# A change to a kernel

A Trainium2 kernel in raw Bass. Each change is traced through the code before it is run; then its result is given, and at the end why.

## The inputs

From the reference program:

~~~python
D_MODEL = 1024
BATCH = 1
SEQ = 256
DEPTH = 1
PLE_DIM = 256
D_POOL = 512
POOL_WINDOWS = (2, 4, 8, 16)
N_POOL_GROUPS = len(POOL_WINDOWS)
POOL_GROUP = D_POOL // N_POOL_GROUPS
D_ATTN = D_MODEL - D_POOL
N_HEADS = 8
HEAD_DIM = D_ATTN // N_HEADS
MOBA_BLOCK = 256
MOBA_TOPK = 3
Q_CHUNK = 32
NUM_BUCKETS = 32
MAX_DISTANCE = 128
D_FF = 2816
CONV_WIDTH = 3
EPS = 1e-6
D_IN = D_POOL + 3 * D_ATTN
DEPTH_2 = 2
N_MEM = 256
N_MIXERS = 3
HEAD_DIM_2 = 64
MIX_HEADS = 12
MIX_WIDTH = MIX_HEADS * HEAD_DIM_2
XA_HEADS = 4
XA_WIDTH = XA_HEADS * HEAD_DIM_2
OUT_IN = MIX_WIDTH + XA_WIDTH
ROPE_THETA = 500000.0
ROT_DIM = HEAD_DIM_2 // 4
LN_EPS = 1e-5
RMS_EPS = 1e-6
DEEPNORM_ALPHA = (2.0 * DEPTH_2) ** 0.25
DEEPNORM_BETA = (8.0 * DEPTH_2) ** -0.25
NSA_KV_HEADS = 4
NSA_GROUP = MIX_HEADS // NSA_KV_HEADS
NSA_KV_WIDTH = NSA_KV_HEADS * HEAD_DIM_2
CMP_LEN = 32
CMP_STRIDE = 16
CMP_HIDDEN = 128
SEL_BLOCK = 64
SEL_TOPK = 16
WINDOW = 512
NSA_QBLOCK = 32
MLA_Q_RANK = 256
def setup_inputs(seed=0):
    out = dict(first_inputs(seed))
    for name, value in second_inputs(seed + 1).items():
        if name != "x":
            out[name + "_2"] = value
    return out
def setup_inputs(seed=0):
    import zlib
    import numpy as np
    out = dict(_drawn_inputs(seed))
    spreads = {}
    factors = {'conv_b': 3.584,
     'nsa_cmp_pe_2': 6.227,
     'mla_q_norm_2': 8.0,
     'mla_kv_norm_2': 8.0,
     'moe_b_grp_2': 6.314,
     'moe_b_exp_2': 8.0}
    for name, (base, spread) in spreads.items():
        noise = np.random.default_rng([zlib.crc32(name.encode()), seed]).standard_normal(out[name].shape)
        drawn = base * np.exp(spread * noise) if base else spread * noise
        out[name] = __import__('jax').numpy.asarray(drawn.astype(out[name].dtype))
    for name, factor in factors.items():
        out[name] = (out[name] * factor).astype(out[name].dtype)
    return out
~~~

## The kernel

This version passes the check below. Parts that the changes do not touch are left out, as marked.

~~~python
from contextlib import ExitStack
import numpy as np
import concourse.bass as bass
from concourse import mybir
F32 = mybir.dt.float32
F32R = mybir.dt.float32r
I32 = mybir.dt.int32
ALU = mybir.AluOpType
ACT = mybir.ActivationFunctionType
AX = mybir.AxisListType
T, D = 256, 1024
KC = 8
# ... lines 13 to 16 left out
CAP = 64
# ... lines 18 to 28 left out
def constants():
# ... lines 30 to 56 left out
    return np.ascontiguousarray(np.concatenate(
        [ident, causal, np.ascontiguousarray(cok).reshape(128, 30), row,
         (p < np.arange(128)[None, :]).astype(np.float32), np.ones((128, 128), np.float32),
         np.broadcast_to(np.arange(CAP, dtype=np.float32) - 1000.0, (128, CAP)),
         np.concatenate([np.eye(CAP)] * 2)], axis=1), np.float32), onehot
C_ID, C_MASK, C_COK, C_INV, C_CNT, C_RANK, C_UP, C_ONE, C_IOTA = 0, 128, 384, 414, 438, 502, 506, 634, 762
C_TWO = C_IOTA + CAP
C_ALL = C_TWO + CAP
# ... lines 65 to 72 left out
        self.psum, self.full_sem, self.evac_sem = psum, full, evac
# ... lines 74 to 120 left out
def build(nc, ins, out, const, onehot, scratch):
    ctx = ExitStack()
    with ctx:
# ... lines 124 to 160 left out
        psum = [ctx.enter_context(nc.psum_tensor(f"ps{i}", [128, 512], F32)) for i in range(8)]
# ... lines 162 to 170 left out
        with ExitStack() as same:
            hTr, yTr = (same.enter_context(nc.sbuf_tensor(n, [128, KC, T], F32R)) for n in ("hTr", "yTr"))
# ... lines 173 to 255 left out
        y_parts = [yTr[:, 4 * i:4 * i + 4, :].rearrange("p c t -> p (c t)") for i in range(2)]
# ... lines 257 to 264 left out
        turned, middle = ring[:, 0:512], ring[:, 512:1024]
# ... lines 266 to 317 left out
        slot_gate = sm(8)
# ... lines 319 to 397 left out
        def half_number(kind, p, ee, ab):
            return 4 * BLOCKS.index((kind, p)) + 2 * ab + ee
        def half_source(i, n):
            (kind, p), ab, ee = BLOCKS[n // 4], n // 2 % 2, n % 2
            w = ins[{"g": "moe_w_gate_2", "u": "moe_w_up_2", "d": "moe_w_down_2"}[kind]][i, 2 * p + ee]
# ... lines 403 to 422 left out
        def half_view(i, kind, p, ee, ab):
            a = halves[i][half_number(kind, p, ee, ab) % NHALF]
            return a.rearrange("p (c n) -> p c n", n=1024 if kind == "d" and p < 7 else 512)
        def down_view(i, p, ee, f, hf):
            if p == 7:
                return half_view(i, "d", p, ee, hf)[:, f, :]
            return half_view(i, "d", p, ee, f // 2)[:, f % 2, hf * 512:hf * 512 + 512]
# ... lines 430 to 540 left out
                j.update(J=count, q0=tiles[-1], todo=[(q, s) for q, sp in enumerate(j["S"]) for s in range(sp[2] // 128)])
                tiles.append(tiles[-1] + len(j["S"]))
# ... lines 543 to 551 left out
        def sync_program(e):
# ... lines 553 to 614 left out
            e.wait_ge(*B.full("h2b", 1))
            e.dma_start(pin, ins["p"][0, 0].rearrange("(t p) d -> p t d", p=128)).then_inc(s_p, 16)
            for i in range(2):
                for w, name in enumerate(("ln_g_2", "ln_b_2")):
                    e.dma_start(lncols[:, i, w, :].rearrange("p (j c) -> p j c", c=NEAR),
                                ins[name][i, 0].rearrange("(j p c) -> p j c", p=128, c=NEAR)).then_inc(s_ln, 16)
            for name in names[names.index("up3"):names.index("oa1") + 1]:
                load(name)
            def expert_half(i, n):
                src = half_source(i, n)
                dst = halves[i][n % NHALF]
                if len(src.shape) == 3:
                    dst = dst.rearrange("p (j n) -> p j n", j=src.shape[1])
                e.dma_start(dst, src).then_inc(s_wh[n % NHALF], 16)
            def expert_loads(i, held, after):
                s = s_m[i]
                for n in range(NHALF):
                    if i == 0 and n == 1:
                        e.wait_ge(*B.full("qt", 2))
                    elif i == 0 and n == 2:
                        e.wait_ge(*consumed(held[0]))
                    elif i == 0 and n == 4:
                        e.wait_ge(*B.full("pt", 5))
                    elif i == 0 and n == 9:
                        e.wait_ge(*consumed(held[1]))
                    elif i == 1 and n in (1, 3):
                        e.wait_ge(*consumed(held[n // 2]))
                    elif i == 1 and n == 5:
                        e.wait_ge(*B.full("mt5", 1))
                    if n == 5:
                        e.wait_ge(s_pv, (40, 72)[i])
                    elif n == 8:
                        e.wait_ge(s_pv, (48, 80)[i])
                    elif n == 11:
                        e.wait_ge(*consumed(held[2]))
                    elif n == 13:
                        e.wait_ge(s_pc, 2 * units[name_of[held[2]]]["pieces"][1])
                    elif n == 18:
                        e.wait_ge(*B.full(f"lg{i}1", 0))
                    expert_half(i, n)
# ... lines 655 to 661 stand in the diff
                    expert_half(i, n)
                if after:
                    e.wait_ge(s["wf"], last_use(11, 12))
                    load(after[2], False)
                    e.wait_ge(s["wf"], last_use(2, 3))
                    load(after[0], False)
                    e.wait_ge(s["wf"], last_use(9, 10))
                    load(after[1], False)
                e.br(f"rest{i}_sp")
                nc.switch_bb(f"rest{i}_sp", before[i])
            expert_loads(0, ("n5", "oa0", "oa1"), ("m0", "m1", "ob0"))
            for name in ("uq", "ukv", "ob1"):
                load(name)
            expert_loads(1, ("uq", "ukv", "ob1"), ())
            e.wait_ge(s_x[0], 7)
            e.dma_start(out[0, 0:128, :], x[:, 0, :]).then_inc(s_out, 16)
            for hf in range(2):
                e.wait_ge(s_x[1], 7 + hf)
                e.dma_start(out[0, 128:256, hf * 512:hf * 512 + 512], x[:, 1, hf * 512:hf * 512 + 512]).then_inc(s_out, 16)
            e.wait_ge(s_out, 48)
            e.br("end_sp")
            for i in range(2):
                nc.switch_bb(f"many{i}_sp", before[i])
                s, after = s_m[i], (("m0", "m1", "ob0"), ())[i]
                for n in range(NHALF, 96):
                    kind, p = BLOCKS[(n - NHALF) // 4]
                    if kind == "d":
                        e.wait_ge(s["dn"], 2 * p + 2)
                    else:
                        e.wait_ge(s["uf"], 8 * p + 8)
                    expert_half(i, n)
                if after:
                    e.wait_ge(s["dn"], 16)
                    for name in after:
                        load(name, False)
                e.br(f"rest{i}_sp")
            nc.switch_bb("end_sp", before[1])
        def tensor_program(e):
            before = {}
            def claim(stage, i):
# ... lines 702 to 1030 left out
                for q in range(4):
                    h, t = 2 * c + q // 2, q % 2
                    ins_ = e.transpose(bk[0:NCMP, q * 128:q * 128 + 128], pc3[t][:, h, :], ident)
                ins_.then_inc(B.sem_full("pt", c))
            await_empty("ks", "kw", "xq", "xh", "cc1")
            attention(1)
            await_empty("o1")
            out_proj("oa", (yTr, hTr), first_piece("oa0"))
            def experts(i):
                s = s_m[i]
                e.wait_ge(B.evac_sem[4], settled[f"moe{i}"][4])
                for t, hf in ((0, 0), (0, 1), (1, 0), (1, 1)):
                    if t and hf:
                        keep_on(psum[4], 1)
                    e.wait_ge(*B.empty(("oa", "ob")[i], 2 * hf + t))
                    bk = claim(f"xr{i}{t}", hf)
                    for q in range(NEAR):
                        ins_ = e.transpose(bk[:, q * 128:q * 128 + 128], z[:, t, 512 * hf + q:512 * hf + 512:NEAR], ident)
                    ins_.then_inc(B.sem_full(f"xr{i}{t}", hf))
                for t in range(2):
                    bk = claim(f"lg{i}{t}", 0)
                    for hf in range(2):
                        e.wait_ge(*B.empty(f"xr{i}{t}", hf))
                        for k in range(4 * hf, 4 * hf + 4):
                            ins_ = e.matmul(bk[:, 0:20], xT[:, k, t * 128:t * 128 + 128], wge[:, i, k, :],
                                            start=(k == 0), stop=(k == KC - 1))
                    ins_.then_inc(B.sem_full(f"lg{i}{t}", 0))
                bk = claim(f"ct{i}", 0)
                keep_on(psum[4], 4)
                e.wait_ge(s_sel, i + 1)
                up, one = cst[:, C_UP:C_UP + 128], cst[:, C_ONE:C_ONE + 128]
                for col, m, l, t, first, last in ((0, 128, up, 0, True, True), (16, 128, one, 0, True, False),
                                                  (16, 128, up, 1, False, True), (32, 1, one[:, 0:1], 0, True, False),
                                                  (32, 1, one[:, 0:1], 1, False, True)):
                    ins_ = e.matmul(bk[0:m, col:col + 16], l, pick[:, t, :, :].rearrange("p g j -> p (g j)"),
                                    start=first, stop=last)
                ins_.then_inc(B.sem_full(f"ct{i}", 0))
                keep_on(psum[4], 3)
                for b, d in enumerate(settled[f"moe{i}"]):
                    e.wait_ge(B.evac_sem[b], d)
# ... lines 1071 to 1077 stand in the diff
                e.sem_inc(s_join, 1)
                e.br(f"rest{i}_pe")
                nc.switch_bb(f"rest{i}_pe", before[i])
            def few_tokens(i, s):
                def gather(m, hf):
                    if m == 0:
                        e.wait_ge(s_pos, i + 1)
                        e.wait_ge(s_xh, 4 * i + 2 * hf + 2)
                    elif hf == 0:
                        e.wait_ge(s["pl"], m)
                        e.wait_ge(s["y0"], 2 * (2 * m - 1))
                        e.wait_ge(s["y1"], 2 * (2 * m - 1))
                    else:
                        e.wait_ge(s["xa"], 2 * m + 1)
                        e.wait_ge(s["xb"], 2 * m + 1)
                    for part in (x_hi, x_lo):
                        if m == 0 and part is x_lo:
                            e.wait_ge(s_xl, 4 * i + 2 * hf + 2)
                        for b in range(2):
                            for c in range(2):
                                for t in range(2):
                                    ins_ = e.matmul(gathered(m, hf, b)[:, c * 256:c * 256 + 256],
                                                    x_block(t, 4 * hf + 2 * b + c, part), one_hots[:, t, :],
                                                    start=(part is x_hi and c == 0 and t == 0),
                                                    stop=(part is x_lo and c == 1 and t == 1), skip_group_check=True)
                            if part is x_lo:
                                ins_.then_inc(s["ga"])
                def project(kind, p, bank):
                    if kind == "g" and p:
                        e.wait_ge(s["bb"], p)
                        e.wait_ge(s["gv"], 2 * p)
                    for ab in range(2):
                        e.wait_ge(s["xa"], 2 * (p // 2) + ab + 1)
                        e.wait_ge(s["xb"], 2 * (p // 2) + ab + 1)
                        for ee in range(2):
                            e.wait_ge(*half_loaded(i, half_number(kind, p, ee, ab)))
                        for c in range(4):
                            for ee in range(2):
                                k = 4 * ab + c
                                o = p % 2 * 128 + ee * 64
                                ins_ = e.matmul(bank[64 * ee:64 * ee + 64, :], xg[:, k, o:o + 64],
                                                half_view(i, kind, p, ee, ab)[:, c, :], start=(k == 0), stop=(k == 7))
                        ins_.then_inc(s["wf"])
                def slots_of(p):
                    e.wait_ge(s["sl"], p + 1)
                    e.wait_ge(s_gate, i + 1)
                    table = [one_hots[:, t, p % 2 * 128:p % 2 * 128 + 128].bitcast(F32) for t in range(2)]
                    for t in range(2):
                        e.transpose(psum[0][:, t * 128:t * 128 + 128], table[t], ident)
                    for t in range(2):
                        ins_ = e.matmul(psum[0][:, 256:258], table[t], gate[:, t, 2 * p:2 * p + 2],
                                        start=(t == 0), stop=(t == 1))
                    ins_.then_inc(s["wb"])
                def down(p):
                    e.wait_ge(s["ht"], p + 1)
                    e.wait_ge(s["xa"], 2 * min(4, (p + 1) // 2 + 1))
                    e.wait_ge(s["xb"], 2 * min(4, (p + 1) // 2 + 1))
                    for part in range(2):
                        for ee in range(2):
                            e.wait_ge(*half_loaded(i, half_number("d", p, ee, part)))
                        if p < 7:
                            blocks = [(f, hf, 0, 512) for f in (2 * part, 2 * part + 1) for hf in range(2)]
                        else:
                            blocks = [(f, part, c, w) for c, w in last_columns(part) for f in range(4)]
                        for f, hf, c, w in blocks:
                            for ee in range(2):
                                o = f * 128 + ee * 64
                                ins_ = e.matmul(psum[2 + hf][64 * ee:64 * ee + 64, c:c + w], turned[:, o:o + 64],
                                                down_view(i, p, ee, f, hf)[:, c:c + w], start=(f == 0), stop=(f == 3))
                            if p == 7 and f == 3 and c + w < 512:
                                ins_.then_inc(s["mo"])
                        ins_.then_inc(s["wf"])
                def last_scatter():
                    e.wait_ge(s["bb"], 8)
                    done = 14
                    for hf in range(2):
                        for c, w in last_columns(hf):
                            done += 1
                            e.wait_ge(s["y0"], done)
                            e.wait_ge(s["y1"], done)
                            for t in range(2):
# ... lines 1159 to 1165 stand in the diff
                    for hf in range(2):
                        e.wait_ge(s["y0"], 2 * p + hf + 1)
                        e.wait_ge(s["y1"], 2 * p + hf + 1)
                        for t in range(2):
                            for part in range(2):
                                ins_ = e.matmul(psum[4 + 2 * t + hf][:, :], hots[:, p % 2, t * 128:t * 128 + 128],
                                                y_parts[part][:, hf * 512:hf * 512 + 512], start=(p == 0 and part == 0),
                                                stop=(p == 7 and part == 1))
                        ins_.then_inc(s["sc"])
                gather(0, 0)
                gather(0, 1)
                keep_on(psum[1], 2)
                for p in range(8):
                    if p:
                        e.wait_ge(s["sl"], p)
                    project("g", p, psum[0])
                    if p:
                        down(p - 1)
                        slots_of(p)
                        e.wait_ge(s["ht"], p)
                    project("u", p, psum[1])
                    if p == 0:
                        slots_of(p)
                    if p in (1, 3, 5):
                        gather(p // 2 + 1, 0)
                    if p:
                        scatter(p - 1)
                    if p in (1, 3, 5):
                        gather(p // 2 + 1, 1)
                    e.wait_ge(s["hm"], p + 1)
                    for f in range(4):
                        ins_ = e.transpose(psum[1][:, f * 128:f * 128 + 128], middle[:, hidden_rows(p, f)], ident)
                    ins_.then_inc(s["tf"])
                down(7)
                last_scatter()
            def many_tokens(i, s):
                for b in range(4):
                    e.wait_ge(s["yx"], b % 2 + 1)
                    for q in range(4):
                        ins_ = e.transpose(psum[4 + b][:, q * 128:q * 128 + 128],
                                           x[:, b % 2, b // 2 * 512 + q:b // 2 * 512 + 512:NEAR], ident)
# ... lines 1207 to 1224 left out
                for ex in range(16):
                    p, ee = ex // 2, ex % 2
                    for kind in "gu":
                        for ab in range(2):
                            e.wait_ge(*half_loaded(i, half_number(kind, p, ee, ab)))
# ... lines 1230 to 1235 left out
                    for f in range(4):
# ... lines 1237 to 1240 left out
                        for gv in range(2):
                            for c in range(KC):
                                wv = half_view(i, "gu"[gv], p, ee, c // 4)
# ... lines 1244 to 1321 left out
            for i in range(2):
                nc.switch_bb(f"many{i}_pe", before[i])
# ... lines 1324 to 1327 left out
                e.br(f"rest{i}_pe")
            nc.switch_bb("end_pe", before[1])
        def vector_program(e):
# ... lines 1331 to 1713 left out
                e.wait_ge(s_xh, 4 * i + 2 * j + t + 1)
                e.scalar_tensor_tensor(as_rows(x_lo[:, t, :])[:, :, m], by_rows(half), rstd[:, t:t + 1],
                                       as_rows(x_hi[:, t, :])[:, :, m].bitcast(F32), ALU.mult,
                                       ALU.subtract).then_inc(s_xl)
            def experts(i):
                s = s_m[i]
                oh4 = ohg.unsqueeze(3).broadcast_to([128, 2, 4, 4])
                for t in range(2):
                    e.wait_ge(*B.full(f"lg{i}{t}", 0))
                    e.scalar_tensor_tensor(scores[:, 5 * t:5 * t + 5, 3:7],
                                           B.ap(f"lg{i}{t}", 0)[:, 0:20].rearrange("p (g j) -> p g j", j=4), rstd[:, t:t + 1],
                                           shift[:, t, :].rearrange("p (g j) -> p g j", j=4), ALU.mult,
                                           ALU.add).then_inc(B.sem_empty(f"lg{i}{t}", 0))
                for t in range(2):
                    e.wait_ge(*B.empty(f"lg{i}{t}", 0))
                score = scores[:, :, 3:7]
                own.step(e.tensor_tensor(beaten[:, :, :, 0:3], rivals(0), score.unsqueeze(3).broadcast_to([128, 10, 4, 3]),
                                         ALU.is_ge))
                own.step(e.tensor_tensor(beaten[:, :, :, 3:6], rivals(4), score.unsqueeze(3).broadcast_to([128, 10, 4, 3]),
                                         ALU.is_gt))
                settle()
                own.step(e.tensor_reduce(tmp_all[:, 240:280], beaten.rearrange("p g j d -> p (g j) d"), AX.X, ALU.add))
                settle()
                own.step(e.tensor_scalar(ohg, place[:, :, 0, :], 1.0, None, ALU.is_lt))
                settle()
                e.scalar_tensor_tensor(pick, place[:, :, 1:5, :], 2.0, oh4, ALU.is_lt, ALU.mult).then_inc(s_sel)
                low_part(i, 0, 0)
                b = B.ap(f"ct{i}", 0)
                e.wait_ge(*B.full(f"ct{i}", 0))
                own.step(e.tensor_reduce(most, b[0:1, 32:48], AX.X, ALU.max))
                settle()
                e.tensor_copy(most_i, most).then_inc(s_most)
                e.scalar_tensor_tensor(pos, pick.rearrange("p t g j -> p (t g j)"), -1000.0, b[:, 0:32],
                                       ALU.mult, ALU.add).then_inc(B.sem_empty(f"ct{i}", 0))
                e.wait_ge(*B.empty(f"ct{i}", 0))
                places(0).then_inc(s_pos)
                low_part(i, 0, 1)
                for t in range(2):
                    low_part(i, 1, t)
                e.wait_ge(s_most, i + 1)
# ... lines 1754 to 1760 stand in the diff
                e.drain()
                e.sem_inc(s_join, 1)
                e.br(f"rest{i}_dve")
                nc.switch_bb(f"rest{i}_dve", before[i])
            iota = cst[:, C_IOTA:C_IOTA + CAP]
            def places(m):
                return e.tensor_tensor(one_hots[:, :, :].rearrange("p t (e s) -> p t e s", e=4),
                                       iota.unsqueeze(1).unsqueeze(1).broadcast_to([128, 2, 4, CAP]),
                                       pos.rearrange("p (t e) -> p t e", t=2)[:, :, 4 * m:4 * m + 4].unsqueeze(3)
                                       .broadcast_to([128, 2, 4, CAP]), ALU.is_equal)
            def gates(i):
                own.step(e.tensor_reduce(gmax, scores[:, :, 3:7], AX.X, ALU.max))
                settle()
                e.tensor_tensor(soft, scores[:, :, 3:7], gmax.unsqueeze(2).broadcast_to([128, 10, 4]), ALU.subtract).then_inc(s_gx)
                e.wait_ge(s_sel, i + 1)
                e.wait_ge(s_gw, i + 1)
                weights = soft.rearrange("p (t g) j -> p t g j", t=2)
                own.step(e.tensor_reduce(gs, weights[:, :, 0, :], AX.X, ALU.add))
                own.step(e.tensor_tensor(gate.rearrange("p t (g j) -> p t g j", g=4), weights[:, :, 1:5, :], pick, ALU.mult))
                settle()
                own.step(e.tensor_reduce(m1, gate, AX.X, ALU.add))
                settle()
                own.step(e.tensor_tensor(m1, m1, gs, ALU.mult))
                settle()
                own.step(e.reciprocal(m2, m1))
                settle()
                e.tensor_tensor(gate, gate, m2.unsqueeze(2).broadcast_to([128, 2, 16]), ALU.mult).then_inc(s_gate)
            def residual(i, scale):
                e.wait_ge(s_r, 32 * (i + 1))
                for t in range(2):
                    if scale:
                        ins_ = e.scalar_tensor_tensor(x[:, t, :], x[:, t, :], rstd[:, t:t + 1], z[:, 0, :], ALU.mult, ALU.mult)
                    else:
                        ins_ = e.tensor_tensor(x[:, t, :], x[:, t, :], z[:, 0, :], ALU.mult)
                    own.step(ins_)
                settle()
                for t in range(2):
                    own.step(e.tensor_tensor(x[:, t, :], x[:, t, :], z[:, 1, :], ALU.add))
                settle()
            def finish_experts(i, full):
                for t, hf in ((0, 0), (1, 0), (0, 1)):
                    add_stats(f"mo{i}", 2 * t + hf, t, hf, full(hf))
                rooted = variance(0)
                add_stats(f"mo{i}", 3, 1, 1, full(1))
                rooted = rooted, variance(1)
                for t in range(2):
                    layer_norm(t, 3 + i, rooted[t])
            def few_tokens(i, s):
                def keep_slots(p):
                    e.wait_ge(s["wb"], p + 1)
                    if p >= 2:
                        e.wait_ge(s["sc"], 2 * (p - 2) + 2)
                    e.tensor_copy(hots[:, p % 2, :], psum[0][:, 0:256]).then_inc(s["bb"])
                    for ee in range(2):
                        e.tensor_copy(slot_gate[64 * ee:64 * ee + 64, p:p + 1],
                                      psum[0][64 * ee:64 * ee + 64, 256 + ee:257 + ee]).then_inc(s["gv"])
                def keep(m, hf):
                    e.wait_ge(s["ga"], 4 * m + 2 * hf + 2)
                    if m:
                        e.wait_ge(s["wf"], block_done("u", 2 * m - 1))
                    for c in range(2):
                        k = 4 * hf + 2 + c
                        ins_ = e.tensor_scalar(xg[:, k, :], gathered(m, hf, 1)[:, c * 256:c * 256 + 256], lncols[:, i, 0, k:k + 1],
                                               lncols[:, i, 1, k:k + 1], ALU.mult, ALU.add)
                    ins_.then_inc(s["xb"])
                def keep_down(p):
                    e.wait_ge(s["gv"], 2 * p + 2)
                    for hf in range(2):
                        part = slice(hf * 512, hf * 512 + 512)
                        e.wait_ge(s["y0"], 2 * p + hf + 1)
                        e.scalar_tensor_tensor(y_parts[1][:, part], psum[2 + hf][:, :], slot_gate[:, p:p + 1],
                                               y_parts[0][:, part].bitcast(F32), ALU.mult,
                                               ALU.subtract).then_inc(s["y1"])
                def last_down():
                    e.wait_ge(s["gv"], 16)
                    done = 14
                    for hf in range(2):
                        for c, w in last_columns(hf):
                            done += 1
                            part = slice(hf * 512 + c, hf * 512 + c + w)
                            e.wait_ge(s["y0"], done)
                            e.scalar_tensor_tensor(y_parts[1][:, part], psum[2 + hf][:, c:c + w], slot_gate[:, 7:8],
                                                   y_parts[0][:, part].bitcast(F32), ALU.mult,
                                                   ALU.subtract).then_inc(s["y1"])
                keep(0, 0)
                keep(0, 1)
                gates(i)
                for p in range(8):
                    if p:
                        keep_slots(p)
                        if p in (1, 3, 5):
                            e.wait_ge(s["ga"], 4 * (p // 2) + 4)
                            places(p // 2 + 1).then_inc(s["pl"])
                        keep_down(p - 1)
                    e.wait_ge(s["sl"], p + 1)
                    e.wait_ge(s["wf"], block_done("u", p))
                    e.tensor_tensor(middle, middle, psum[1][:, :], ALU.mult).then_inc(s["hm"])
                    if p == 0:
                        keep_slots(0)
                    if p in (1, 3, 5):
                        for hf in range(2):
                            keep(p // 2 + 1, hf)
                    if p == 6:
                        residual(i, True)
                last_down()
            def many_tokens(i, s):
                gates(i)
                for t in range(2):
                    e.tensor_scalar(x[:, t, :], x[:, t, :], rstd[:, t:t + 1], None, ALU.mult).then_inc(s["yx"])
                for b in range(4):
                    e.wait_ge(s["xa"], b + 1)
                    for q in range(4):
                        k = b // 2 * 4 + q
                        ins_ = e.tensor_scalar(xT_all[:, k, b % 2 * 128:b % 2 * 128 + 128], psum[4 + b][:, q * 128:q * 128 + 128],
                                               lncols[:, i, 0, k:k + 1], lncols[:, i, 1, k:k + 1], ALU.mult, ALU.add)
                    ins_.then_inc(s["xb"])
                e.wait_ge(s["gh"], 1)
                e.tensor_copy(gT[0:16, :], psum[0][0:16, 0:256]).then_inc(s["mo"])
                for n in range(64):
                    e.wait_ge(s["ua"], n + 1)
                    tm = tms[n % 3]
                    e.tensor_tensor(tm, tm, psum[1 + n % 3][:, 256:512], ALU.mult).then_inc(s["uv"])
                e.wait_ge(s["yx"], 2)
                residual(i, False)
            experts(0)
# ... lines 1886 to 1944 left out
            for i in range(2):
                nc.switch_bb(f"many{i}_dve", before[i])
# ... lines 1947 to 1953 left out
                e.br(f"rest{i}_dve")
            nc.switch_bb("end_dve", before[1])
        def scalar_program(e):
# ... lines 1957 to 1960 left out
            def evac(stage, i, dst, src, scale=None, full=None):
# ... lines 1962 to 1964 left out
                else:
                    e.mul(dst, src, scale).then_inc(B.sem_empty(stage, i))
            def high(stage, i, dst, src, scale=None, full=None):
# ... lines 1968 to 1970 left out
                else:
                    e.mul(dst, src, scale).then_inc(s_hi)
# ... lines 1973 to 2143 left out
            keys("ks", ksT)
            cast(p0 + 6, p0 + 7)
            hidden(0)
            cast(p0 + 7, p0 + 8)
            first_row(6, 4, 420, p0 + 3)
            hidden(1)
            for i in (0, 2):
                evac("qt", i, qT2[:, 2 * i:2 * i + 2, :], B.ap("qt", i)[:, :].rearrange("p (c t) -> p c t", c=2), -0.125)
            for kv in range(2):
                evac(f"cc{kv}", 0, kcm[kv][0:NCMP, :, :], B.ap(f"cc{kv}", 0)[0:NCMP, 0:256].rearrange("p (h d) -> p h d", h=4))
            for i in (6, 7):
                e.wait_ge(*B.empty("n", i))
            e.activation(sgt, pjB[:, :, 2304 - PJ_B:2340 - PJ_B], ACT.Sigmoid).then_inc(s_sgt)
            p0 = first_piece("n3")
            cast(p0 + 4, p0 + 7)
            first_row(8, 3, 512, p0 + 3)
            for t in range(2):
                e.wait_ge(s_csx, t + 1)
                e.activation(pc3[t], pc3[t], ACT.Exp).then_inc(s_cse)
            evac("xh", 0, xqT[:, 1, :], B.ap("xh", 0)[:, 0:256], -0.125, used(first_piece("n5"), 1))
            keys("kw", kwT)
            evac("xq", 0, xqT[:, 0, :], B.ap("xq", 0)[:, 0:256], -0.125)
            for c in (0, 2, 4):
                evac("pt", c, PcT2[c][0:NCMP, :, :], B.ap("pt", c)[0:NCMP, :].rearrange("p (h t) -> p h t", h=2))
            attention(1, 0)
            p0 = first_piece("oa0")
            cast(p0 + 2, p0 + 8)
            def experts(i):
                s = s_m[i]
                for t in range(2):
                    for c in range(2):
                        evac(f"xr{i}{t}", c, xT[:, 4 * c:4 * c + 4, t * 128:t * 128 + 128],
                             B.ap(f"xr{i}{t}", c)[:, :].rearrange("p (c t) -> p c t", c=4))
                for j in range(2):
                    for t in range(2):
                        m, half = slice(128 * j, 128 * j + 128), x[:, t, 512 * j:512 * j + 512]
                        if j == 0:
                            e.wait_ge(s_x[t], 4 + 2 * i)
                            e.wait_ge(s_rstd, 9 + 6 * i + t)
                        e.mul(as_rows(x_hi[:, t, :])[:, :, m], by_rows(half), rstd[:, t:t + 1]).then_inc(s_xh)
# ... lines 2184 to 2190 stand in the diff
                e.sem_inc(s_join, 1)
                e.br(f"rest{i}_act")
                nc.switch_bb(f"rest{i}_act", before[i])
            def few_tokens(i, s):
                def keep(m, hf):
                    e.wait_ge(s["ga"], 4 * m + 2 * hf + 1)
                    if m:
                        e.wait_ge(s["wf"], block_done("u", 2 * m - 1))
                    for c in range(2):
                        k = 4 * hf + c
                        ins_ = e.activation(xg[:, k, :], gathered(m, hf, 0)[:, c * 256:c * 256 + 256], ACT.Identity,
                                            bias=lncols[:, i, 1, k:k + 1], scale=lncols[:, i, 0, k:k + 1])
                    ins_.then_inc(s["xa"])
                def keep_down(p):
                    e.wait_ge(s["gv"], 2 * p + 2)
                    for hf in range(2):
                        e.wait_ge(s["wf"], block_done("d", p))
                        if p:
                            e.wait_ge(s["sc"], 2 * (p - 1) + hf + 1)
                        e.mul(y_parts[0][:, hf * 512:hf * 512 + 512], psum[2 + hf][:, :],
                              slot_gate[:, p:p + 1]).then_inc(s["y0"])
                def last_down():
                    e.wait_ge(s["gv"], 16)
                    for hf in range(2):
                        for c, w in last_columns(hf):
                            if hf and c == 0:
                                e.wait_ge(s["mo"], 1)
                            else:
                                e.wait_ge(s["wf"], block_done("d", 7) - (hf == 0))
                            e.wait_ge(s["sc"], 12 + hf + 1)
                            e.mul(y_parts[0][:, hf * 512 + c:hf * 512 + c + w], psum[2 + hf][:, c:c + w],
                                  slot_gate[:, 7:8]).then_inc(s["y0"])
                keep(0, 0)
                keep(0, 1)
                exponentials(i)
                for p in range(8):
                    e.wait_ge(s["wf"], block_done("g", p))
                    if p:
                        e.wait_ge(s["tf"], p)
                    e.activation(middle, psum[0][:, :], ACT.Silu).then_inc(s["sl"])
                    if p:
                        keep_down(p - 1)
                    if p in (1, 3, 5):
                        for hf in range(2):
                            keep(p // 2 + 1, hf)
                    e.wait_ge(s["tf"], p + 1)
                    if p:
                        e.wait_ge(s["wf"], block_done("d", p - 1))
                    e.copy(turned, psum[1][:, :]).then_inc(s["ht"])
                last_down()
            def exponentials(i):
                e.wait_ge(s_gx, i + 1)
                e.activation(soft, soft, ACT.Exp).then_inc(s_gw)
            def many_tokens(i, s):
                exponentials(i)
                for ex in range(16):
                    e.wait_ge(s["gh"], ex + 2)
                    if ex >= 2:
                        e.wait_ge(s["pl"], 4 * ex - 4)
                    e.copy(gbcs[ex % 2], psum[0][:, 0:256]).then_inc(s["y0"])
                    for f in range(4):
                        n = 4 * ex + f
                        e.wait_ge(s["uf"], n + 1)
                        if n >= 3:
                            e.wait_ge(s["pl"], n - 2)
                        e.activation(tms[n % 3], psum[1 + n % 3][:, 0:256], ACT.Silu).then_inc(s["ua"])
            experts(0)
            p0 = first_piece("m0")
            cast(p0, p0 + 2)
            for t in range(2):
                turned_high("x4", 2 * t, t, hTr)
            cast(p0 + 2, p0 + 4)
            cast(p0 + 4, p0 + 7)
            evac("m", 0, pm[:, 0, 0:416], B.ap("m", 0)[:, 0:416], None, used(p0 + 3, 0))
# ... lines 2265 to 2307 left out
            for i in range(2):
                nc.switch_bb(f"many{i}_act", before[i])
# ... lines 2310 to 2313 left out
                e.br(f"rest{i}_act")
            nc.switch_bb("end_act", before[1])
        def pool_program(e):
# ... lines 2317 to 2366 left out
                inverse_root(rstd[:, 2 + t:3 + t])
                inverse_root(rstd[:, t:t + 1])
            e.wait_ge(s_z, 4)
            gain(1, ins["g_ffn_post"][0])
            for j in range(NJ):
                e.wait_ge(s_h2h, j + 1)
                e.drain()
                e.tensor_tensor(h2l[:, j, :], gbs[j % 3], h2h[:, j, :].bitcast(F32), ALU.subtract).then_inc(s_h2)
            for t in range(2):
                inverse_root(rstd[:, 2 + t:3 + t])
            def norm_gains(i):
                for w, name in enumerate(("ln_g_2", "ln_b_2")):
                    e.dma_start(z[:, w, :], ins[name][i, 0].partition_broadcast(128)).then_inc(s_r, 16)
                gain(0, ins["ln_g_2"][i, 1])
                gain(1, ins["ln_b_2"][i, 1])
            e.wait_ge(s_x[1], 2)
            e.wait_ge(*B.empty("pe", 0))
            for kv in range(2):
                X = kvX[kv]
                e.drain()
                e.memset(X[:, 4, :], 0.0)
                e.drain()
                e.tensor_copy(X[:, 4, 0:32:2], peT[:, kv * 16:kv * 16 + 16]).then_inc(s_kcz)
                e.drain()
                e.memset(X[64:128, 0:4, T - 1:T], 0.0).then_inc(s_kcz)
            e.drain()
            e.memset(kcB, 0.0).then_inc(s_kcz)
            e.drain()
            e.memset(hs, 0.0).then_inc(s_kcz)
            for t in range(2):
                e.wait_ge(s_x[t], 3)
            for a in (0, 320):
                e.drain()
                e.memset(kcp[:, a:a + 64], 0.0).then_inc(s_kcz)
            attention(1)
            for t in range(2):
                inverse_root(rstd[:, t:t + 1])
            def experts(i):
                s = s_m[i]
                e.wait_ge(s_most, i + 1)
# ... lines 2407 to 2413 stand in the diff
                for t in range(2):
                    inverse_root(rstd[:, t:t + 1])
                e.drain()
                e.sem_inc(s_join, 1)
                e.br(f"rest{i}_pool")
                nc.switch_bb(f"rest{i}_pool", before[i])
            experts(0)
            p0 = first_piece("m0")
            phi, plo = (a[:, 0:piece[p0][2]] for a in pieces[p0 % 4])
            e.wait_ge(s_cast, p0 + 1)
            e.drain()
            e.tensor_tensor(plo, slot_of("m0")[:, 0:piece[p0][2]], phi.bitcast(F32), ALU.subtract).then_inc(s_cut)
            for n in range(2):
                inverse_root(rsm[:, n, :])
            e.wait_ge(s_mrope, 2)
            e.wait_ge(*used(first_piece("m1") + 3, 1))
            for part in range(3):
                for t in range(2):
                    if part == 2:
                        e.wait_ge(*B.full("mt1", 1))
                    e.drain()
                    e.tensor_copy(qks[1][part % 2][:, t, :, 64:96],
                                  pm[:, t, 384:416].unsqueeze(1).broadcast_to([128, 4, 32])).then_inc(s_kp)
            attention(2)
            for t in range(2):
                inverse_root(rstd[:, t:t + 1])
            experts(1)
            e.br("end_pool")
            for i in range(2):
                nc.switch_bb(f"many{i}_pool", before[i])
                s = s_m[i]
                root.n = at_branch[i]
                for n64 in range(64):
                    ex, f = n64 // 4, n64 % 4
                    e.wait_ge(s["uv"], n64 + 1)
                    e.wait_ge(s["y0"], ex + 1)
                    if ex >= 2:
                        e.wait_ge(s["dn"], ex - 1)
                    e.drain()
                    e.tensor_tensor(yes[ex % 2][:, f * 256:f * 256 + 256], tms[n64 % 3], gbcs[ex % 2],
# ... lines 2454 to 2460 left out
                e.br(f"rest{i}_pool")
# ... lines 2462 to 2502 left out
~~~

## The check

Each version is built for the chip and then run in the instruction-level simulator with its race detector on. The run must end, and the outputs must be finite and agree with the reference within bounds. A version can fail by a data race, a semaphore race, a deadlock, NaN or inf, wrong values, a read of memory that it has not written, or a refusal by the build. The simulator fills memory that was never written with NaN and refuses most reads of bytes that still belong to an earlier tile. The race detector takes semaphore waits and drains, with what follows from them, as order. Queue order serves between TensorE's matmuls and transposes, except in the row-tile case below; on another engine it does not order a compute instruction's write after an earlier compute instruction's read, whatever the distance. It also counts as data races, when nothing orders them, two engines on one PSUM bank and 32-partition quadrant, reads included; two matmuls from different row tiles of one tiling mode into one bank and quadrant; and two Pool instructions in which different Q7 cores both read or both write the same 16 partitions, the cores being counted from each operand's start partition. A wait on an engine's compute instruction covers its earlier compute instructions. Most reads of SBUF or PSUM bytes last written under another tensor's name are refused, padding included.

## Change 1, to the kernel above

~~~diff
--- before.py
+++ after.py
@@ -655,7 +655,7 @@
                 e.wait_ge(s_most, i + 1)
                 n = e.value_load(most_i, min_val=0, max_val=T)
                 before[i] = nc.cur_bb
-                e.br_cond(n <= 1, f"few{i}_sp", f"many{i}_sp")
+                e.br_cond(n <= CAP, f"few{i}_sp", f"many{i}_sp")
                 nc.switch_bb(f"few{i}_sp", before[i])
                 for n in range(NHALF, 96):
                     e.wait_ge(s["wf"], half_done(n - NHALF))
@@ -1071,7 +1071,7 @@
                 e.wait_ge(s_most, i + 1)
                 n = e.value_load(most_i, min_val=0, max_val=T)
                 before[i] = nc.cur_bb
-                e.br_cond(n <= 1, f"few{i}_pe", f"many{i}_pe")
+                e.br_cond(n <= CAP, f"few{i}_pe", f"many{i}_pe")
                 nc.switch_bb(f"few{i}_pe", before[i])
                 few_tokens(i, s)
                 e.drain()
@@ -1159,7 +1159,7 @@
                                 for part in range(2):
                                     ins_ = e.matmul(psum[4 + 2 * t + hf][:, c:c + w], hots[:, 1, t * 128:t * 128 + 128],
                                                     y_parts[part][:, hf * 512 + c:hf * 512 + c + w], start=False,
-                                                    stop=(part == 1))
+                                                    stop=(part == 1 and c + w == 512))
                             ins_.then_inc(s["sc"])
                 def scatter(p):
                     e.wait_ge(s["bb"], p + 1)
@@ -1754,7 +1754,7 @@
                 n = e.value_load(most_i, min_val=0, max_val=T)
                 at_branch[i] = own.n, root.n
                 before[i] = nc.cur_bb
-                e.br_cond(n <= 1, f"few{i}_dve", f"many{i}_dve")
+                e.br_cond(n <= CAP, f"few{i}_dve", f"many{i}_dve")
                 nc.switch_bb(f"few{i}_dve", before[i])
                 few_tokens(i, s)
                 finish_experts(i, lambda hf: (s["sc"], 15 + 2 * hf))
@@ -2184,7 +2184,7 @@
                 e.wait_ge(s_most, i + 1)
                 n = e.value_load(most_i, min_val=0, max_val=T)
                 before[i] = nc.cur_bb
-                e.br_cond(n <= 1, f"few{i}_act", f"many{i}_act")
+                e.br_cond(n <= CAP, f"few{i}_act", f"many{i}_act")
                 nc.switch_bb(f"few{i}_act", before[i])
                 few_tokens(i, s)
                 e.drain()
@@ -2407,7 +2407,7 @@
                 n = e.value_load(most_i, min_val=0, max_val=T)
                 at_branch[i] = root.n
                 before[i] = nc.cur_bb
-                e.br_cond(n <= 1, f"few{i}_pool", f"many{i}_pool")
+                e.br_cond(n <= CAP, f"few{i}_pool", f"many{i}_pool")
                 nc.switch_bb(f"few{i}_pool", before[i])
                 e.wait_ge(s["ga"], 16)
                 norm_gains(i)
~~~

### Trace

1. Hunks in order.
- SP: `n <= 1` becomes `n <= CAP`; selects `few{i}_sp`, expert loads gated on `s["wf"]`.
- PE: same; selects `few_tokens` (banks 0 to 7, `wf ga wb sc tf mo`).
- `last_scatter`: `stop` only on the piece with `c + w == 512`; banks `4 + 2*t + hf`.
- DVE, ACT, Pool: same threshold; select their `few` blocks.

2. Which branch runs? `pick` keeps `place < 2.0` within one chosen group: 256 × 2 = 512 picks over 16 experts, so `most` ≥ 32. The passing version therefore always ran `many`. With a mean of 32, `most <= 64` is likely in at least one layer, though the bias factors 6.314 and 8.0 may skew it. All five engines load the same `most_i` after `s_most`, so they agree.

3. Slots: `pos = -1000*pick + count`, `iota` = -1000..-937. `is_equal` matches only picked tokens with rank 0..63, which `n <= 64` guarantees.

4. The `stop` flag. The Trainium skill, "PSUM — Partial Sum Buffer", states that the last-matmul flag has no effect on hardware. `scatter(0)` opens each bank with `start=True`; p = 1..6 and `last_scatter` add. The group now closes once per bank, at its final piece. Values are unchanged. How groups are tracked is not printed.

5. Counters. `wf` order: g0 (1,2), u0 (3,4), g1 (5,6), d0 (7,8), u1 (9,10), and so on; `block_done` is left out. `ga`: 2 per gather, 8 gathers, 16 in all, matching Pool's wait for 16. `y0`/`y1`: 2 per p for p = 0..6 gives 14, matching `done = 14`. `sc`: 14 before `last_scatter`; `15 + 2*hf` gives 15 and 17, which fits one piece for hf 0 and two for hf 1. `mo` is then incremented once, on hf 1's first piece, and ACT waits `mo >= 1`.

6. Bank 0. `slots_of(p)` overwrites after `sl >= p+1`, ACT's Silu read. DVE `keep_slots` waits `wb >= p+1`. `project("g", p)` waits `bb >= p` and `gv >= 2p`. For p = 1 that is `gv >= 2`, both copies of `keep_slots(0)`. Within `slots_of`, `start=(t == 0)` clears bits, not the transposed columns 0:256.

7. Bank 1. `project("u", p)` waits `ht >= p`, ACT's copy. DVE reads after `block_done("u", p)`. The transposes wait `hm >= p+1`, and the copy waits `tf >= p+1`. Is `middle` overwritten early? Silu(p) waits `tf >= p`, which follows `hm >= p`. `turned` is rewritten after `block_done("d", p-1)`. No gap remains.

8. Banks 2 and 3. ACT `mul` reads, then DVE waits `y0`. Is DVE's hf 0 read concurrent with ACT's hf 1 read? Those are banks 2 and 3, distinct. Is `down(p)` ordered after the reads of p-1? `scatter(p-1)` precedes it on PE and waits `y0`, `y1 >= 2(p-1)+2`. `y_parts[0]` is rewritten after `sc >= 2(p-1)+hf+1`, and DVE's `y_parts[1]` write follows through `y0`. `gathered()` is left out; its hf 0 waits `y0`, `y1 >= 2(2m-1)` cover the readers of `down(2m-2)`.

9. Last block, bank 3. `down(7)` part 1 issues piece (c=0, f=0..3), increments `mo`, and continues at once with the second piece into `psum[3][:, c:c+w]`. ACT `last_down` for `hf and c == 0` waits only `mo >= 1` and `sc >= 14`, then reads `psum[3][:, 0:w]` on 128 partitions. Is that read ordered against the second piece's matmuls? `sc >= 14` comes from `scatter(6)`, earlier on PE than `down(7)`. `gv >= 16` is earlier too. Between the pieces the loop has no wait on `y0` or `y1`. If both pieces share bank 3, PE writes and ACT reads one bank and quadrant unordered. The same skill page counts disjoint columns as a collision.

10. Does it share? `psum[2 + hf]` with `hf = part` is the same tensor for both pieces, as printed. `last_columns` is left out, but the `mo` increment exists only when `c + w < 512`, and ACT's `mo` wait at hf 1, c 0 needs it; without it the run would hang. So a later piece follows in the same bank. Further on, DVE reads piece 1 after `y0 >= 16` while ACT reads piece 2 of bank 3 after `wf` only, with no `y1` wait: a second read-against-read conflict.

11. Earlier same-engine hazards. `places(m)` rewrites `one_hots` after `ga`, and `keep_slots(p)` before it waited `wb`. DVE rewrites `middle` behind `sl`. `hots[:, p % 2]` waits `sc >= 2(p-2)+2`. `residual` waits `s_r`, and Pool's load into `z` follows `ga >= 16`. None of these shows a fault.

12. Weighing. Counts close without a deadlock, and the `stop` change is harmless. The `few` path, once taken, has an unordered PE write and ACT read on bank 3 in the last block on every schedule, followed by the ACT and DVE pair. This precedes any value check. A pass needs `most > 64` in both layers, or a detector that does not flag these pairs. The forecast is a data race.

Verdict before the run: it fails with a data race (chance of passing: 38 in 100).

### Result

The version failed with a data race.

~~~text
PsumBankConflict: PSUM bank conflict (core 0): Activation READ(ps3) and the earlier PE WRITE(ps3) both use PSUM bank 3, partitions 0-31, and nothing orders them: the earlier instruction is PE instruction #3541 and engine Activation is only synchronized with PE instructions through #3534.
Prior Instruction I-5342 :  PE Matmult out=[dt.float32@ps3_set+256:[[512, 64], [1, 256]]] in=[dt.float32@ring_set+4864:[[5120, 128], [1, 256]], dt.float32@ring_set+384:[[5120, 128], [1, 64]]] start_tensor_calc=False stop_tensor_calc=True tile_size=(128, 64) tile_position=(0, 0) 
Current Instruction I-13524 : ACT Activation wait:S[s_sc0]>=14 out=[dt.float32r@yTr_set+512:[[2048, 128], [1, 256]]] in=[dt.float32@ps3_set:[[512, 128], [1, 256]], 0, dt.float32@small_set+1402:[[1464, 128], [1, 1]], 0] func=ActivationFunctionType.Identity  update:S[s_y00]++1
~~~

## Trying a fix

Steps 9 and 10 found this: I-13524 is ACT's read of `ps3` columns 0:256, and I-5342, PE #3541, writes columns 256:512; `mo` reaches only #3534. The repair tried here waits for both pieces, and holds ACT's second read behind DVE's first.

~~~diff
--- before.py
+++ after.py
@@ -1145,6 +1145,4 @@
                                 ins_ = e.matmul(psum[2 + hf][64 * ee:64 * ee + 64, c:c + w], turned[:, o:o + 64],
                                                 down_view(i, p, ee, f, hf)[:, c:c + w], start=(f == 0), stop=(f == 3))
-                            if p == 7 and f == 3 and c + w < 512:
-                                ins_.then_inc(s["mo"])
                         ins_.then_inc(s["wf"])
                 def last_scatter():
@@ -2214,8 +2212,7 @@
                     for hf in range(2):
                         for c, w in last_columns(hf):
-                            if hf and c == 0:
-                                e.wait_ge(s["mo"], 1)
-                            else:
-                                e.wait_ge(s["wf"], block_done("d", 7) - (hf == 0))
+                            e.wait_ge(s["wf"], block_done("d", 7) - (hf == 0))
+                            if hf and c:
+                                e.wait_ge(s["y1"], 16)
                             e.wait_ge(s["sc"], 12 + hf + 1)
                             e.mul(y_parts[0][:, hf * 512 + c:hf * 512 + c + w], psum[2 + hf][:, c:c + w],
~~~

The final `wf` count follows both pieces in bank 3, so ACT no longer reads beside PE. `y1 >= 16` then puts DVE's first-piece read before ACT's second, and `y0 >= 17` orders DVE's last read. DVE needs only `y0 >= 16` to supply that count, so no cycle arises. Faults in the later statistics or in the second layer may still be hidden, but the counts printed there close, so a pass is likely. Chance of passing: 83 in 100.

The patched version passed the check.

The run confirms that the simulator finds no conflict left in bank 3; the patched version was not run on a chip. The patch cures the fault: ACT's first-piece read now follows all of `down(7)`, and its second read follows DVE's first. The overlap through `mo` is given up, with its increment. That `wf` count rests on the left-out `block_done`, and the 16 in `y1 >= 16` on the left-out `last_columns` giving one piece for `hf` 0, which fits the printed `15 + 2 * hf`. "DVE needs only `y0 >= 16`" omits `gv >= 16`, which its own `keep_slots` supplies. The `stop` hunk was not tested alone.

## Why change 1 failed

The rule comes from the Trainium skill, "PSUM — Partial Sum Buffer": two engines on one bank and quadrant collide even at disjoint columns, reads against reads included. The chip raises a collision error and the reader can get wrong data, so a chip would be harmed whenever the two overlap (not run). The blamed lines also stand in the passing kernel, where `n <= 1` kept them from running.

The trace in hindsight. Step 9 decided it, naming the reported pair. Steps 5 and 10 inferred the left-out `last_columns`; the message bears out two pieces of 256 columns for `hf` 1. Steps 7 and 8 leaned on the left-out `block_done` and `gathered`. Step 2's doubt is settled for layer 0: `s_sc0` shows that the `few` path ran. The second fault in step 10, DVE on piece 1 against ACT on piece 2, was not reported, since the run stopped first; the patched version lacks it, as ACT waits for `y1 >= 16` before piece 2.

To carry over. When a changed branch threshold brings unexecuted code to life, trace that code as new. Where a PSUM result is split by columns and a semaphore releases the first piece early, check that the later pieces are written and read in another bank or behind a wait on the first piece's readers; otherwise release the first piece only after the last write to the bank, and take the readers in turn.
